# A change to a kernel

A Trainium2 kernel in raw Bass. Each change is traced through the code before it is run; then its result is given, and at the end why.

## The inputs

From the reference program:

~~~python
D_MODEL = 1024
BATCH = 1
SEQ = 512
DEPTH = 1
D_CONV = D_MODEL // 2
CONV_WIDTH = 31
M_INNER = D_MODEL // 2
M_HEADS = 4
M_HEAD_DIM = M_INNER // M_HEADS
QK_CONV_WIDTH = 4
CHUNK = 64
N_GROUPS = 4
E_PER_GROUP = 8
N_EXPERTS = N_GROUPS * E_PER_GROUP
TOP_K = 2
D_EXPERT = D_MODEL // 2
EXPERT_ROWS = 128
RMS_EPS = 1e-6
LN_EPS = 1e-5
IN_WIDTHS = (D_CONV, D_CONV, M_INNER, M_INNER, M_INNER, M_INNER, M_HEADS, M_HEADS, D_MODEL, D_MODEL)
D_IN = 2 * D_CONV + 4 * M_INNER + 2 * M_HEADS + 2 * D_MODEL
DEPTH_2 = 2
N_A_LAYERS = DEPTH_2 // 2
N_B_LAYERS = DEPTH_2 - N_A_LAYERS
A_HEADS = 8
A_DK = 128
A_DV = 128
A_CONV = 4
A_CHUNK = 64
A_QK = A_HEADS * A_DK
A_V = A_HEADS * A_DV
A_IN = 2 * A_QK + 2 * A_V + 2 * A_HEADS
B_HEADS = 16
B_KV_HEADS = 4
B_GROUP = B_HEADS // B_KV_HEADS
B_DH = 64
B_WINDOW = 128
B_BLOCK = 128
FFN_DIM = 2816
FFN_CONV = 3
EPS = 1e-6
_drawn_inputs = setup_inputs
def setup_inputs(seed=0):
    out = dict(first_inputs(seed))
    for name, value in second_inputs(seed + 1).items():
        if name != "x":
            out[name + "_2"] = value
    return out
def setup_inputs(seed=0):
    import zlib
    import numpy as np
    out = dict(_drawn_inputs(seed))
    spreads = {}
    factors = {'g_norm1': 6.671,
     'conv_dw_b': 5.256,
     'conv_ln_g': 8.0,
     'conv_ln_b': 6.669,
     'qk_conv_b': 7.338,
     'm_norm_g': 8.0,
     'g_norm2': 3.239,
     'b_rg': 8.0,
     'b_re': 8.0,
     'kv_norm_2': 3.631,
     'kv_b_2': 3.668,
     'b_norm_2': 6.147,
     'b_b_q_2': 8.0,
     'b_b_o_2': 9.834,
     'f_conv_b_2': 2.992,
     'b_sinks_2': 7.7}
    for name, (base, spread) in spreads.items():
        noise = np.random.default_rng([zlib.crc32(name.encode()), seed]).standard_normal(out[name].shape)
        drawn = base * np.exp(spread * noise) if base else spread * noise
        out[name] = __import__('jax').numpy.asarray(drawn.astype(out[name].dtype))
    for name, factor in factors.items():
        out[name] = (out[name] * factor).astype(out[name].dtype)
    return out
~~~

## The kernel

This version passes the check below. Parts that the changes do not touch are left out, as marked.

~~~python
from contextlib import ExitStack
import numpy as np
import concourse.bass as bass
from concourse import mybir
ALU = mybir.AluOpType
ACT = mybir.ActivationFunctionType
AX = mybir.AxisListType.X
F32 = mybir.dt.float32
F32R = mybir.dt.float32r
I32 = mybir.dt.int32
P = 128
D = 1024
T = 512
KD = D // P
NT = T // P
# ... lines 16 to 19 left out
QTAPS = 4
MH = 4
E = 32
NG = 4
# ... lines 24 to 32 stand in the diff
AH = 16
HD = 64
KVH = 4
FF = 2816
# ... lines 37 to 45 left out
    NVEC += _w
ROWS = [("b_router", NG + E), ("a_gate", 2 * DH), ("kv_b_v", 256), ("sinks", AH)]
ROFF, NROW = {}, 0
for _n, _w in ROWS:
# ... lines 50 to 56 stand in the diff
    NCST += _w
UNITS1 = [f"in{i}" for i in range(10)] + ["conv_out", "m_out", "w_out0", "w_out1"]
UNITS2 = ([f"a_in{i}" for i in range(8)] + ["a_out0", "a_out1"] + [f"up0_{i}" for i in range(FU)]
          + [f"down0_{i}" for i in range(6)] + ["kv", "w_q0", "w_q1", "w_o0", "w_o1"]
# ... lines 61 to 63 left out
UIDX = {n: i for i, n in enumerate(UNITS)}
# ... lines 65 to 100 left out
def build(nc, xt_in, wada, wall, wexp, w_if, w_router, w_ab, vecs, rows, b_if, cst_in, ints, att_bias, out_t):
# ... lines 102 to 105 left out
    with ctx:
# ... lines 107 to 109 left out
        def S(name):
            if name not in sems:
                sems[name] = ctx.enter_context(nc.semaphore(name))
            return sems[name]
        PS = ctx.enter_context(nc.psum_tensor("PS", [P, 8, 512], F32))
# ... lines 115 to 127 left out
        A = sb("A", [P, 59, 512])
# ... lines 129 to 140 left out
        def C(name):
            w = dict(CONSTS)[name]
            return cst[:, COFF[name]:COFF[name] + w]
# ... lines 144 to 146 left out
        ident, ones = C("ident"), C("ones")
# ... lines 148 to 152 left out
        both = sb("both", [P, NG + E])
# ... lines 154 to 157 left out
        blki = sb("blki", [1, 2 * PAIRS_ALL + 1], I32)
        used_r = [0]
        def carve(*dims):
            n = int(np.prod(dims))
            v = A[:, 48:59, :].rearrange("p a b -> p (a b)")[:, used_r[0]:used_r[0] + n]
            used_r[0] += n
            if len(dims) == 2:
                return v.rearrange("p (a b) -> p a b", b=dims[1])
            if len(dims) == 3:
                return v.rearrange("p (a b c) -> p a b c", b=dims[1], c=dims[2])
            return v
        lg = carve(NT, NG + E)
        rs = [carve(NT) for _ in range(14)]
        r4 = [carve(NT, NG) for _ in range(3)]
# ... lines 172 to 178 stand in the diff
        posi = sb("posi", [P, 2, NT], I32)
        rstdT = sb("rstdT", [P, NT])
        wab = sb("wab", [P, KD, 2 * DH])
# ... lines 182 to 212 left out
        o_sum, o_std = [sb(f"o_{n}", [P, NT, DH]) for n in ("sum", "std")]
        l_sum = [A[:, u, :] for u in (24, 25, 26, 27, 28, 29, 54, 55, 56, 57, 58)] + [rstd[:]] + [A[:, u, :] for u in (24, 25, 26, 27)]
        g_last = ab[:, :, 0:DH]
# ... lines 216 to 226 stand in the diff
                if first <= u and u + n <= first + size:
                    return v[:, u - first:u - first + n, :]
        PRODUCTS = 5
        def m_done(i, step):
            return PRODUCTS * i + (step + 1)
        def rwait(eng, sem, value):
            eng.wait_ge(sem, value)
            eng.sem_inc(S("waits"), 1)
        def doubles(eng):
            eng.wait_ge(S("blocks"), 1)
            return eng.value_load(blki[0:1, 2 * PAIRS_ALL:2 * PAIRS_ALL + 1], min_val=DOUBLES_MIN, max_val=DOUBLES_MAX)
# ... lines 238 to 288 left out
        def _(sp):
# ... lines 290 to 323 left out
            def gate_of(q, j, e):
                sp.dma_start(moe_gate[q][j], e[:, 0].rearrange("a p k n -> p (a k) n")).then_inc(S(f"wg{q}{j}"), 16)
            def up_of(j, e):
                sp.dma_start(moe_up[j], e[:, 1].rearrange("a p k n -> p (a k) n")).then_inc(S(f"wu{j}"), 16)
            def down_of(j, e):
                sp.dma_start(moe_dn[j], e[:, 2].rearrange("a p k n -> p (a k) n")).then_inc(S(f"wd{j}"), 16)
# ... lines 330 to 334 left out
            up_of(1, wexp[1:2])
            sp.wait_ge(S("mm"), UNIT_USED["w_out0"])
            gate_of(1, 0, wexp[2:3])
            sp.wait_ge(S("mm"), UNIT_USED["w_out1"])
            down_of(0, wexp[0:1])
            gate_of(1, 1, wexp[3:4])
            for t in range(NT):
                sp.wait_ge(S("ht_ev"), t + 1)
                sp.dma_start(f_tok[t * P:(t + 1) * P, :], A[:, 40 + 2 * t:42 + 2 * t, :].rearrange("p a b -> p (a b)")).then_inc(S("f_tok"), 16)
            sp.wait_ge(S("logits"), 2)
            down_of(1, wexp[1:2])
# ... lines 346 to 370 stand in the diff
                sp.dma_start(ring[:, u % 2], wall[u]).then_inc(S(f"unit{u % 2}"), 16)
            for j in range(2):
                rwait(sp, S(f"sc{j}"), 32 * n + 16 * NT)
            rwait(sp, S("m_pc"), 2 * PRODUCTS * n)
# ... lines 375 to 379 left out
            def load_up(layer):
# ... lines 381 to 383 left out
                with sp.Fori(0, (FU - 3) // 2) as i:
                    for j in range(2):
                        sp.wait_ge(S("mm"), 8 * i + UNIT_USED[UNITS[u0 + j]])
                        sp.dma_start(ring[:, (u0 + j) % 2], wall[bass.ds(2 * i + u0 + 2 + j, 1)].rearrange("a p k n -> p (a k) n")).then_inc(S(f"unit{(u0 + j) % 2}"), 16)
# ... lines 388 to 406 left out
        def _(pe):
# ... lines 408 to 603 left out
            pe.wait_ge(S("asg"), 1)
            every = asg[2].rearrange("p a b -> p (a b)")
            mm(PS[:, 7, 0:NT * E], ones, every, start=True, stop=True)
            mm(PS[:, 6, 0:NT * E], C("tri_strict"), every, start=True, stop=True).then_inc(S("rank"), 1)
            n = doubles(pe)
            pe.wait_ge(S("ht_ev"), NT)
            def rows_T(count):
                for j in range(2):
                    pe.wait_ge(S(f"xg{j}"), count)
                for k in range(KD):
# ... lines 614 to 620 stand in the diff
                    for j in range(2):
                        last = mm(PS[HALF * j:HALF * (j + 1), bank, :], x_main[:, k // 4, (k % 4) * P + HALF * j:(k % 4) * P + HALF * (j + 1)],
                                  w[j][:, k, :], start=k == 0, stop=k == KD - 1)
                last.then_inc(S("m_pc"), 1)
            rows_T(16)
            with pe.Fori(0, n) as d:
                for q in range(2):
                    for j in range(2):
                        pe.wait_ge(S(f"wg{q}{j}"), 16 * d + 16)
                    pe.wait_ge(S("m_x"), 4 * d + (2 * q + 1))
                    main_of(3, moe_gate[q])
                    for j in range(2):
# ... lines 633 to 654 stand in the diff
                    for j in range(2):
                        pe.wait_ge(S(f"wd{j}"), 32 * d + 16 * (q + 1))
                    for half in range(2):
                        for k in range(4):
                            for j in range(2):
                                last = mm(PS[HALF * j:HALF * (j + 1), 6 + half, :], hT_main[:, k * P + HALF * j:k * P + HALF * (j + 1)],
# ... lines 661 to 672 stand in the diff
                for k in range(KD):
                    last = nc.tensor.transpose(PS[:, k, t * P:(t + 1) * P], A[:, 16 + 2 * t + k // 4, (k % 4) * P:(k % 4 + 1) * P], ident)
                    if t == NT - 1:
# ... lines 676 to 776 left out
            def row_sums(c):
                heads(6 * (c % 2), lambda hd: dl[1][:, c, hd:hd + 1].broadcast_to([P, P]), lambda hd: C("tri_incl")).then_inc(S("d_gc"), 1)
# ... lines 779 to 973 left out
        def _(act):
            a_ = nc.scalar.activation
            chain = [0]
            def link(ins):
                chain[0] += 1
                ins.then_inc(S("act"), 1)
                act.wait_ge(S("act"), chain[0])
# ... lines 981 to 983 left out
            def norm(n, between=()):
# ... lines 985 to 998 left out
                inv_sqrt(token_scale if n == 3 else rstd[:], PS[:, NORM_BANK[n], :], 0, 1.0 / (QUARTER * D if n in GROUPED else D)).then_inc(S("std"), 1)
            act.wait_ge(S("small"), 32)
            act.wait_ge(S("eps"), 5)
            a_(sil_rows[:, :, 0:1], V("c", 0, KD).rearrange("p (a b) -> p a b", b=1), ACT.Silu).then_inc(S("eps"), 1)
            a_(silc[:], V("c", 0, KD), ACT.Silu).then_inc(S("eps"), 1)
            norm(0)
            def ada_rows_out(a):
                act.wait_ge(S("ada_row"), a + 1)
                a_(ada_sums(a), PS[:, ada_bank(a), :], ACT.Copy).then_inc(S("ada_ev"), 1)
            def w_hi_in(p):
                if p < PIECES_IN:
# ... lines 1010 to 1013 left out
                    a_(in_hi(p), ring[:, g % 2, :, j * P:(j + 1) * P], ACT.Copy).then_inc(S("w_hi"), 1)
            for a in range(4):
                ada_rows_out(a)
            for k in range(KD):
                act.wait_ge(S("h"), k + 1)
                a_(x_r[:, k, :], h[:, k, :], ACT.Copy).then_inc(S("h_hi"), 1)
# ... lines 1020 to 1029 left out
            for g in range(10):
                for j in range(4):
# ... lines 1032 to 1036 left out
                    a_(A[:, 4 * g + j, :], PS[:, 4 * (g % 2) + j, :], ACT.Copy if g in (0, 2, 3, 4) else ACT.Sigmoid).then_inc(S("ev_act"), 1)
                    if g == 0 and j == 0:
                        ada_rows_out(5)
                    if p == 36:
                        act.wait_ge(S("gT_mm"), 1)
                        a_(A[:, 16:20, :], PS[:, 0:4, :], ACT.Copy).then_inc(S("ev_act"), 1)
                    if p == 37:
                        for n, m in enumerate(HEAD_ORDER):
                            act.wait_ge(S("qk_cv"), n + 1)
                            a_(A[:, 44 + m, :], A[:, 44 + m, :], ACT.Silu).then_inc(S("qk"), 1)
# ... lines 1047 to 1054 left out
            def out_w_hi(q):
# ... lines 1056 to 1058 left out
                    act.wait_ge(S("mm"), out_tile(q - 4))
                a_(out_hi(q), ring[:, slot, ks, cols], ACT.Copy).then_inc(S("w_hi"), 1)
            def last_w_hi(p):
# ... lines 1062 to 1065 left out
                a_(in_hi(p), ring[:, slot, :, (p % 4) * P:(p % 4 + 1) * P], ACT.Copy).then_inc(S("w_hi"), 1)
            act.wait_ge(S("gT_ev"), 1)
            for hd in range(MH):
# ... lines 1069 to 1071 left out
                for s in range(NT):
# ... lines 1073 to 1075 left out
                    if s < NT - 1:
                        a_(A[:, 52 + s, (s + 1) * P:T], A[:, 0, (s + 1) * P:T], ACT.Exp, bias=bias).then_inc(S("ml_w"), 1)
                if hd == 0:
                    for i in range(CT):
                        act.wait_ge(S("cl_n"), i + 1)
                        a_(A[:, 40 + i, :], A[:, 40 + i, :], ACT.Silu, bias=V("conv_ln_b", i)).then_inc(S("ya_in"), 1)
# ... lines 1082 to 1085 left out
                for i in HEAD_INPUTS[hd]:
                    act.wait_ge(S("ya_in"), i + 1)
                    a_(h_r[:, i, :], A[:, 40 + i, :], ACT.Copy).then_inc(S("h_hi"), 1)
# ... lines 1089 to 1102 left out
            for hd in range(MH):
                out_w_hi(8 + hd)
                act.wait_ge(S("hm"), hd + 1)
                a_(hid_r[:, 16 + hd, :], A[:, 8 + hd, :], ACT.Copy).then_inc(S("h_hi"), 1)
            for q in range(12, 16):
                out_w_hi(q)
            for k in range(KD):
# ... lines 1110 to 1112 left out
                a_(merged_hi(k), A[:, 24 + k, :], ACT.Copy).then_inc(S("h_hi"), 1)
# ... lines 1114 to 1120 left out
            a_(lgT, PS[:, 1, :], ACT.Copy).then_inc(S("rexp"), 1)
            for t in range(NT):
                act.wait_ge(S("ht_mm"), t + 1)
                a_(A[:, 40 + 2 * t:42 + 2 * t, :], PS[:, 2 + 2 * (t % 2):4 + 2 * (t % 2), :], ACT.Copy).then_inc(S("ht_ev"), 1)
            act.wait_ge(S("rg"), 1)
            a_(r4[0], r4[0], ACT.Exp).then_inc(S("rexp"), 1)
            act.wait_ge(S("rg"), 2)
            a_(rs[8], rs[8], ACT.Exp).then_inc(S("rexp"), 1)
            n = doubles(act)
            def rows_out(count):
# ... lines 1131 to 1145 stand in the diff
                    act.wait_ge(S("m_pc"), done + m_done(q, 3))
                    rwait(act, S("sc0"), 32 * d + 16 * (q + NT))
# ... lines 1148 to 1155 stand in the diff
                act.wait_ge(S(f"unit{slot}"), 16 * (u // 2 + 1) if load_count is None else load_count)
                if free_count is not None or u > NU1:
                    act.wait_ge(S("mm"), tile_done(u - 1, j) if free_count is None else free_count)
                a_(w_hi_r[:, :, j * P:(j + 1) * P], ring[:, slot, :, j * P:(j + 1) * P], ACT.Copy).then_inc(S("w_hi"), 1)
            def h_hi(ready, count, src=None, dst=None):
                for k in range(KD):
                    act.wait_ge(S(ready), count - KD + k + 1)
                    a_((h_hi_r if dst is None else dst)[:, k, :], h[:, k, :] if src is None else A[:, src + k, :], ACT.Copy).then_inc(S("h_hi"), 1)
            def x_hi(n, gain_name, first=0, dst=h_hi_r, free=None):
                for k in range(KD):
# ... lines 1166 to 1168 left out
                    a_(dst[:, k, :], x[:, k, :], ACT.Identity, scale=V(gain_name, first + k)).then_inc(S("h_hi"), 1)
# ... lines 1170 to 1177 left out
            def sum_out(i):
# ... lines 1179 to 1181 left out
                a_(l_sum[i], PS[:, 4 * ((i // 4 + 1) % 2) + i % 4, :], ACT.Copy).then_inc(S("l_ev"), 1)
            for m in range(24):
# ... lines 1184 to 1204 left out
                a_(u, u, ACT.Silu).then_inc(S("a_silu"), 1)
# ... lines 1206 to 1217 left out
            for g in (6, 7):
                for j in range(4):
# ... lines 1220 to 1223 left out
                    a_(u, u, ACT.Silu).then_inc(S("ev_act"), 1)
# ... lines 1225 to 1235 left out
            for t in range(NT):
                b = 4 * (t % 2)
                act.wait_ge(S("vk_mm"), 2 * t + 1)
                a_(v_tok[t], heads_of(b), ACT.Copy).then_inc(S("vt"), 1)
                act.wait_ge(S("vk_mm"), 2 * t + 2)
                a_(k_tok[t], heads_of(b + 2), ACT.Copy).then_inc(S("kt"), 1)
# ... lines 1242 to 1257 left out
            a_(inv_t[32:64, :, 32:64], inv_t[32:64, :, 0:32], ACT.Copy).then_inc(S("d_la"), 1)
# ... lines 1259 to 1264 left out
            for c in range(NT):
                act.wait_ge(S("d_lm"), NT + c + 1)
                for lo in (0, 64):
                    a_(inv[c][lo:lo + 32, :, lo + 32:lo + 64], PS[lo:lo + 32, 4 + c, 0:256].rearrange("p (a b) -> p a b", b=32), ACT.Copy, scale=-1.0).then_inc(S("d_la"), 1)
            for c in range(NT):
                act.wait_ge(S("d_lm"), 4 * NT + c + 1)
                a_(kw[:, :, c * P:(c + 1) * P], heads_of(2 * (c % 2)), ACT.Copy, scale=-1.0).then_inc(S("d_la"), 1)
# ... lines 1272 to 1281 left out
            def o_hi(c):
                cols = slice(c * P, (c + 1) * P)
                act.wait_ge(S("o"), 2 * c + 2)
                a_(hid_r[:, 0:DH, cols], h[:, :, cols], ACT.Copy).then_inc(S("h_hi"), 2)
# ... lines 1286 to 1389 left out
        def _(dve):
            chain = [0]
            ts, tt, stt, cp = nc.vector.tensor_scalar, nc.vector.tensor_tensor, nc.vector.scalar_tensor_tensor, nc.vector.tensor_copy
            def link(ins):
                chain[0] += 1
                ins.then_inc(S("dve"), 1)
                dve.wait_ge(S("dve"), chain[0])
# ... lines 1397 to 1522 left out
            def out_w_lo(q):
                slot, ks, cols = out_piece(q)
                dve.wait_ge(S("w_hi"), PIECES_IN + q + 1)
                tt(ring_r[:, slot, ks, cols], ring[:, slot, ks, cols], out_hi(q).bitcast(F32), ALU.subtract).then_inc(S("w_lo"), 1)
            def last_w_lo(p):
                slot, cols = unit_slot(f"w_out{p // 4}"), slice((p % 4) * P, (p % 4 + 1) * P)
                dve.wait_ge(S("w_hi"), PIECES_IN + 16 + p + 1)
                tt(ring_r[:, slot, :, cols], ring[:, slot, :, cols], in_hi(p).bitcast(F32), ALU.subtract).then_inc(S("w_lo"), 1)
            def merged_lo(k):
                dve.wait_ge(S("h_hi"), 2 * KD + k + 1)
                tt(a_r(24 + k)[:, 0, :], A[:, 24 + k, :], merged_hi(k).bitcast(F32), ALU.subtract).then_inc(S("h_lo"), 1)
            def head_weights(hd):
                dve.wait_ge(S("ml_s"), s_scores(hd))
                for s in range(NT):
                    dve.wait_ge(S("ml_w"), 7 * hd + min(2 * s + 2, 7))
                    stt(A[:, 52 + s, s * P:T], score_place(s), float(P) ** -0.5, A[:, 52 + s, s * P:T], ALU.mult, ALU.mult).then_inc(S("ml_p"), 1)
# ... lines 1539 to 1547 left out
            for hd in range(MH):
# ... lines 1549 to 1552 left out
                for i in HEAD_INPUTS[hd]:
                    dve.wait_ge(S("h_hi"), KD + i + 1)
                    tt(h_hi_r[:, 2 + i, :], A[:, 40 + i, :], h_r[:, i, :].bitcast(F32), ALU.subtract).then_inc(S("h_lo"), 1)
# ... lines 1556 to 1558 left out
                dve.wait_ge(S("mm"), out_tile(q))
# ... lines 1560 to 1569 left out
            for hd in range(MH):
                dve.wait_ge(S("ml_mu"), hd + 1)
                stt(A[:, 8 + hd, :], PS[:, 4 + hd, :], -1.0 / P, A[:, 8 + hd, :], ALU.mult, ALU.add).then_inc(S("ml_d"), 1)
# ... lines 1573 to 1580 left out
            for hd in range(MH):
                dve.wait_ge(S("h_hi"), KD + CT + hd + 1)
                tt(hid_r[:, 8 + hd, :], A[:, 8 + hd, :], hid_r[:, 16 + hd, :].bitcast(F32), ALU.subtract).then_inc(S("h_lo"), 1)
# ... lines 1584 to 1630 left out
            tt(both[:], ident[:, 0:NG + E], ident[:, HALF:HALF + NG + E], ALU.add).then_inc(S("eps"), 1)
# ... lines 1632 to 1635 left out
            tt(r4[0], lg[:, :, 0:NG], b3(rs[0], NG), ALU.subtract).then_inc(S("rg"), 1)
# ... lines 1637 to 1647 left out
            first_of(r8[4], r8[3], rs[4], "iota8", EPG, r8[1])
            tt(rs[8], rs[4], rs[3], ALU.subtract).then_inc(S("rg"), 1)
            for c in range(2):
                link(tt(four(asg[c]), over_g(r8[2 + 2 * c]), over_e(r4[1]), ALU.mult))
            tt(asg[2], asg[0], asg[1], ALU.add).then_inc(S("asg"), 1)
            def by_expert(v):
                return v.rearrange("p (a b) -> p a b", a=1).broadcast_to([P, NT, E])
            dve.wait_ge(S("rank"), 1)
            in_tile, rank = (PS[:, b, 0:NT * E].rearrange("p (a b) -> p a b", b=E) for b in (7, 6))
            link(nc.vector.memset(asg[5][:, 0, :], 0.0))
            link(cp(asg[5][:, 1, :], in_tile[:, 0, :]))
            for t in range(1, NT):
# ... lines 1660 to 1676 stand in the diff
                link(nc.vector.tensor_reduce(rs[9 + c], asg[4], AX, ALU.add))
                cp(posi[:, c, :], rs[9 + c]).then_inc(S("posi"), 1)
            pend = er[4][0:1, :].rearrange("p (a b) -> p a b", a=1).broadcast_to([1, MORE, E])
            link(tt(blk[0:1], pend, C("iotab")[0:1, :].rearrange("p (a b) -> p a b", b=1).broadcast_to([1, MORE, E]), ALU.is_le))
# ... lines 1681 to 1687 stand in the diff
            link(nc.vector.tensor_reduce(rs[1], r4[0], AX, ALU.add))
            link(nc.vector.reciprocal(rs[2], rs[1]))
            link(ts(rs[5], rs[8], 1.0, None, ALU.add))
            link(nc.vector.reciprocal(rs[6], rs[5]))
            link(tt(wtok[:, 0, :], rs[6], rs[2], ALU.mult))
# ... lines 1693 to 1699 stand in the diff
                for q in range(2):
                    dve.wait_ge(S("m_sg"), 4 * d + (2 * q + 1))
# ... lines 1702 to 1710 stand in the diff
                cols = slice(j * P, (j + 1) * P)
                tt(ring_r[:, slot, :, cols], ring[:, slot, :, cols], w_hi_r[:, :, cols].bitcast(F32), ALU.subtract).then_inc(S("w_lo"), 1)
            for j in range(4):
                w_lo(NU1, j)
            dve.wait_ge(S("small2"), 112)
            link(cp(wab_hi, wab[:]))
            link(tt(wab_lo, wab[:], wab_hi.bitcast(F32), ALU.subtract))
            for t in range(NT):
# ... lines 1719 to 1722 left out
                stt(yy, y2[:, 0:D], wtok[:, 0, t:t + 1], yy, ALU.mult, ALU.add).then_inc(S("y_sum"), 1)
            def a_lo(k):
                dve.wait_ge(S("h_hi"), KD * (1 + MIX_SETS) + k + 1)
                stt(h_r[:, k, :], x[:, k, :], gm[:, 0, k:k + 1], h_hi_r[:, k, :].bitcast(F32), ALU.mult, ALU.subtract).then_inc(S("h_lo"), 1)
            for k in range(KD):
                dve.wait_ge(S("yT"), k + 1)
                stt(x[:, k, :], PS[:, k, :], mod[:, 40 + k:41 + k], x[:, k, :], ALU.mult, ALU.add).then_inc(S("xt"), 1)
# ... lines 1730 to 1735 left out
            def h_lo(src=None):
                for k in range(KD):
                    dve.wait_ge(S("h_hi"), KD * h_sets[0] + k + 1)
                    v, r, top = (h[:, k, :], h_r[:, k, :], h_hi_r[:, k, :]) if src is None else (A[:, src + k, :], top_r[:, k, :], hb_hi_r[:, k, :])
                    tt(r, v, top.bitcast(F32), ALU.subtract).then_inc(S("h_lo"), 1)
                h_sets[0] += 1
            def x_lo(split, ks, gain_name, first=0, dst=h_r, top=h_hi_r, free=None):
                for k in ks:
# ... lines 1744 to 1746 left out
                    stt(dst[:, k, :], x[:, k, :], V(gain_name, first + k), top[:, k, :].bitcast(F32), ALU.mult, ALU.subtract).then_inc(S("h_lo"), 1)
# ... lines 1748 to 1757 left out
            cp(ab_rows, PS[0:2 * DH, 4, :]).then_inc(S("ab_ev"), 1)
# ... lines 1759 to 1766 left out
            for m in range(24):
# ... lines 1768 to 1774 left out
                if m == 8:
# ... lines 1776 to 1781 left out
                    stt(dl[1][:], dl[1][:], -1.0, glast[:].rearrange("p (a b) -> p a b", a=1).broadcast_to([P, NT, DH]), ALU.mult, ALU.mult).then_inc(S("g"), 1)
# ... lines 1783 to 1789 left out
                if m in (20, 21):
                    for i in range(4 * (m - 20), 4 * (m - 20) + 4):
                        dve.wait_ge(S("l_r"), i + 1)
                        stt(A[:, i, :], A[:, i, :], float(P) ** -0.5, l_sum[i], ALU.mult, ALU.mult).then_inc(S("l_n"), 1)
# ... lines 1794 to 1811 left out
            cp(dl[2][:], PS[:, 7, 0:32].rearrange("p (a b) -> p a b", b=DH)).then_inc(S("gc"), 1)
# ... lines 1813 to 1824 left out
            for c in range(NT):
# ... lines 1826 to 1828 left out
                cp(dl[5][:, c, :], attn[c][:, :, P - 1]).then_inc(S("d_dl"), 1)
# ... lines 1830 to 1895 left out
            def ffn(layer, g_up, g_dn):
# ... lines 1897 to 1900 left out
                def unit(u, par, i):
                    done = [0]
                    def flink(ins):
                        done[0] += 1
                        ins.then_inc(S("dve_f"), 1)
                        dve.wait_ge(S("dve_f"), LINKS * u + (LINKS * FU * layer + done[0]))
                    for j in range(4):
# ... lines 1908 to 1918 left out
                        stt(t[:, 2:T], z[:, 0:T - 2], col("f_conv_w", 3 * layer * 2 * FT), t[:, 2:T], ALU.mult, ALU.add).then_inc(S("ev_dve"), 1)
# ... lines 1920 to 1925 left out
                def hidden(tiles):
                    for t in tiles:
                        dve.wait_ge(S("f_hi"), FT * layer + t + 1)
                        tt(hid_r[:, t, :], A[:, t, :], hidden_hi(t).bitcast(F32), ALU.subtract).then_inc(S("f_lo"), 1)
# ... lines 1930 to 1952 left out
            for j in range(4):
# ... lines 1954 to 1957 left out
                if j < 2:
                    link(tt(A[:, 8 + j, :], src, rstd[:], ALU.mult))
                    ts(A[:, 8 + j, :], A[:, 8 + j, :], V("kv_b", j), None, ALU.add).then_inc(S("ev_dve"), 1)
                else:
                    if j == 2:
                        dve.wait_ge(S("rT_mm"), 1)
                        cp(rstdT[:], PS[:, 3, 0:NT]).then_inc(S("rT"), 1)
                        dve.wait_ge(S("rT"), 1)
                    for t in range(2 * j - 4, 2 * j - 2):
                        part = slice(256 * (t % 2), 256 * (t % 2) + 256)
# ... lines 1968 to 1971 left out
            for m in range(2):
                for j in range(4):
# ... lines 1974 to 1977 left out
                    ts(A[:, 4 * m + j, :], A[:, 4 * m + j, :], V("b_b_q", 4 * m + j), float(HD) ** -0.5, ALU.add, ALU.mult).then_inc(S("ev_dve"), 1)
            def maxima(u):
# ... lines 1980 to 1993 left out
                ts(sm[0][:, j, :], sm[3][:, j, :], -1.0, None, ALU.mult).then_inc(S("at_m"), 1)
                tt(sm[2][:, j, :], sink, sm[3][:, j, :], ALU.subtract).then_inc(S("at_m"), 1)
# ... lines 1996 to 2001 left out
            def block_lo(b):
                cols = slice(b * P, (b + 1) * P)
                dve.wait_ge(S("h_hi"), KD * h_sets[0] + 2 * (b + 1))
                tt(h_r[:, :, cols], h[:, :, cols], h_hi_r[:, :, cols].bitcast(F32), ALU.subtract).then_inc(S("h_lo"), 2)
# ... lines 2006 to 2028 left out
        def _(pool):
# ... lines 2030 to 2032 left out
            for t in range(NT):
                for c in range(2):
                    pool.indirect_dma_start(slots, bass.IndirectOffsetOnAxis(ap=posi[:, c, t:t + 1], axis=0),
                                            tok[:, 2 * t + c, :], None).then_inc(S(f"sc{c}"), 16)
            n = doubles(pool)
# ... lines 2038 to 2044 stand in the diff
                pool.indirect_dma_start(xg[j].rearrange("p a b -> p (a b)"), None, f_tok,
                                        bass.IndirectOffsetOnAxis(ap=idx[0:rows_of[j], q, j, 0:1], axis=0), bounds_check=T - 1,
                                        oob_is_err=False).then_inc(S(f"xg{j}"), 16)
            for j in range(2):
                places(0, 0, j)
            for j in range(2):
                rwait(pool, S(f"idx{j}"), 16)
                gather(0, j)
                places(1, 1, j)
            with pool.Fori(0, n) as d:
                for q in range(2):
                    for j in range(2):
                        rwait(pool, S(f"idx{j}"), 32 * d + 16 * (q + 2))
                        rwait(pool, S("m_tr"), 8 * d + (4 * q + j + 1))
                        gather(1 - q, j)
                    for j in range(2):
                        rwait(pool, S(f"sc{j}"), 32 * d + 16 * (q + NT - 1))
                        nc.gpsimd.tensor_copy(sidx[0:rows_of[j], q, j, :], idx[0:rows_of[j], q, j, :]).then_inc(S("sidx"), 1)
                    rwait(pool, S("sidx"), 4 * d + (2 * q + 2))
                    for j in range(2):
                        places(2 * d + (q + 2), q, j)
                    for j in range(2):
                        rwait(pool, S(f"m_y{j}"), 2 * d + (q + 2))
# ... lines 2068 to 2070 left out
            for j in range(2):
                rwait(pool, S(f"xg{j}"), 32 * n + 16)
                rwait(pool, S(f"idx{j}"), 32 * n + 32)
# ... lines 2074 to 2090 left out
def pack(I):
# ... lines 2092 to 2138 left out
               f_conv_b=g["f_conv_b_2"], final_norm=g["final_norm_2"])
    vecs = np.concatenate([feat(np.ascontiguousarray(src[n])) for n, _ in VECS], 1)
    assert vecs.shape == (P, NVEC)
    rows = np.concatenate([g["b_rg"][0], g["b_re"][0], g["a_dt_bias_2"][0], g["a_A_log_2"][0], g["kv_b_2"][256:], g["b_sinks_2"][0]])
# ... lines 2143 to 2153 stand in the diff
    ints = np.concatenate([tokens, none], 1).astype(np.int32)
    dist = p + P - np.arange(2 * P)[None, :]
    slopes = 2.0 ** (-8.0 * np.arange(1, AH + 1, dtype=np.float32) / AH)
    ok = (dist >= 0) & (dist < P)
    att = np.where(ok[:, None, :], -slopes[None, :, None] * dist[:, None, :], NEG).astype(np.float32)
    xt = np.ascontiguousarray(g["x"][0].T.reshape(KD, P, T).transpose(1, 0, 2))
    return dict(xt_in=xt, wada=wada, wall=wall, wexp=we, w_if=wif, w_router=np.ascontiguousarray(wr), w_ab=np.ascontiguousarray(wab),
                vecs=vecs, rows=rows, b_if=np.ascontiguousarray(g["b_if"].reshape(8, 1)), cst_in=cst, ints=ints, att_bias=att)
# ... lines 2162 to 2171 left out
~~~

## The check

Each version is built for the chip and then run in the instruction-level simulator with its race detector on. The run must end, and the outputs must be finite and agree with the reference within bounds. A version can fail by a data race, a semaphore race, a deadlock, NaN or inf, wrong values, a read of memory that it has not written, or a refusal by the build. The simulator fills memory that was never written with NaN and refuses most reads of bytes that still belong to an earlier tile. The race detector takes semaphore waits and drains, with what follows from them, as order. Queue order serves between TensorE's matmuls and transposes, except in the row-tile case below; on another engine it does not order a compute instruction's write after an earlier compute instruction's read, whatever the distance. It also counts as data races, when nothing orders them, two engines on one PSUM bank and 32-partition quadrant, reads included; two matmuls from different row tiles of one tiling mode into one bank and quadrant; and two Pool instructions in which different Q7 cores both read or both write the same 16 partitions, the cores being counted from each operand's start partition. A wait on an engine's compute instruction covers its earlier compute instructions. Most reads of SBUF or PSUM bytes last written under another tensor's name are refused, padding included.

## Change 1, to the kernel above

~~~diff
--- before.py
+++ after.py
@@ -24,9 +24,10 @@
 EPG = 8
 HALF, QUARTER = 64, 32
 CAP = HALF + QUARTER
-PAIR_ROWS = 2 * CAP
+PAIR_ROWS = 2 * HALF + QUARTER
 PAIRS = E // 2
-MORE = 2 * T // (CAP + 1)
+FIXED = 2
+MORE = 2 * (2 * T // (CAP + 1 + HALF + 1))
 PAIRS_ALL = PAIRS + MORE
 SLOT_COLS = -(-(PAIRS_ALL + 2) * PAIR_ROWS // P)
 DH = 8
@@ -50,7 +51,7 @@
     ROFF[_n] = NROW
     NROW += _w
 CONSTS = [("ident", P), ("ones", P), ("after", P), ("tri_strict", P), ("tri_incl", P),
-          ("iota4", NG), ("iota8", EPG), ("iotab", MORE), ("iotae", E), ("slot0", E), ("slot1", E), ("slot2", E)]
+          ("iota4", NG), ("iota8", EPG), ("iotab", MORE), ("iotap", E), ("slot0", E), ("slot2", E)]
 COFF, NCST = {}, 0
 for _n, _w in CONSTS:
     COFF[_n] = NCST
@@ -172,7 +173,7 @@
         r8 = [carve(NT, EPG) for _ in range(5)]
         asg = [carve(NT, E) for _ in range(6)]
         lgT = rstd[:]
-        er = [carve(E) for _ in range(6)]
+        er = [carve(E) for _ in range(8)]
         blk = carve(MORE, E)
         blkf = carve(MORE + 1)
         assert used_r[0] <= 11 * 512
@@ -216,11 +217,11 @@
         token_scale = A[:, 23, :]
         moe_up, moe_dn = [A[:, 0:8], A[:, 32:40]], [A[:, 24:32], h[:]]
         moe_gate = [[A[:, 8:16], A[:, 16:24]], [ring[:, 0], ring[:, 1]]]
-        xg = [A[:, 40:42, :], A[0:HALF, 42:44, :]]
-        x_main, x_rest = A[:, 44:46, :], A[:, 46, :]
-        hid_main, hid_rest = A[:, 47, :], A[0:HALF, 48, :]
-        hT_main, hT_rest = A[:, 49, :], A[:, 50, 0:4 * HALF]
-        yb = [A[:, 51:53, :], A[0:HALF, 53:55, :]]
+        xg = [A[:, 40:42, :], A[0:QUARTER, 42:44, :]]
+        x_main, x_rest = A[:, 44:46, :], A[:, 46, 0:KD * QUARTER]
+        hid_main, hid_rest = A[:, 47, :], A[0:HALF, 48, 0:256]
+        hT_main, hT_rest = A[:, 49, :], A[:, 50, 0:2 * HALF]
+        yb = [A[:, 51:53, :], A[0:QUARTER, 53:55, :]]
         DOUBLES_MIN, DOUBLES_MAX = PAIRS // 2, -(-PAIRS_ALL // 2)
         def a_r(u, n=1):
             for first, size, v in ((0, FT, hid_r), (22, 8, hb_hi_r), (30, 8, w_hi_r), (38, 8, h_hi_r), (46, 13, top_r)):
@@ -346,25 +347,33 @@
             for j in range(2):
                 sp.wait_ge(S("m_pc"), m_done(0, 2))
                 up_of(j, wexp[2 + j:3 + j])
-            for j in range(2):
-                sp.wait_ge(S("m_pc"), m_done(0, 4))
-                down_of(j, wexp[2 + j:3 + j])
             n = doubles(sp)
-            def expert(i, j):
-                e = sp.value_load(blki[0:1, bass.ds(2 * i + j, 1)], min_val=0, max_val=E - 1)
-                return wexp[bass.ds(e, 1)]
+            def experts(pair):
+                return [wexp[bass.ds(sp.value_load(blki[0:1, bass.ds(2 * pair + j, 1)], min_val=0, max_val=E - 1), 1)] for j in range(2)]
+            def downs(es):
+                for j in range(2):
+                    down_of(j, es[j])
+            def gates(q, es):
+                for j in range(2):
+                    gate_of(q, j, es[j])
+            def ups(es):
+                for j in range(2):
+                    up_of(j, es[j])
             with sp.Fori(1, n) as d:
-                for q in range(2):
-                    es = [expert(2 * d + q, j) for j in range(2)]
-                    rwait(sp, S("m_pc"), 2 * PRODUCTS * d + m_done(q - 2, 2))
-                    for j in range(2):
-                        gate_of(q, j, es[j])
-                    rwait(sp, S("m_pc"), 2 * PRODUCTS * d + m_done(q - 1, 2))
-                    for j in range(2):
-                        up_of(j, es[j])
-                    rwait(sp, S("m_pc"), 2 * PRODUCTS * d + m_done(q - 1, 4))
-                    for j in range(2):
-                        down_of(j, es[j])
+                done = 2 * PRODUCTS * d
+                before, first, second = experts(2 * d - 1), experts(2 * d), experts(2 * d + 1)
+                gates(0, first)
+                rwait(sp, S("m_pc"), done + m_done(-2, 4))
+                downs(before)
+                rwait(sp, S("m_pc"), done + m_done(-1, 2))
+                ups(first)
+                gates(1, second)
+                rwait(sp, S("m_pc"), done + m_done(-1, 4))
+                downs(first)
+                rwait(sp, S("m_pc"), done + m_done(0, 2))
+                ups(second)
+            rwait(sp, S("m_y1"), 2 * n)
+            downs(experts(2 * n - 1))
             rwait(sp, S("m_sg"), 4 * n)
             sp.dma_start(wab[:], w_ab).then_inc(S("small2"), 16)
             for u in range(NU1, NU1 + 2):
@@ -614,7 +623,7 @@
                     last = nc.tensor.transpose(PS[:, k // 4, (k % 4) * P:(k % 4 + 1) * P], xg[0][:, k // 4, (k % 4) * P:(k % 4 + 1) * P], ident)
                 last.then_inc(S("m_tr"), 1)
                 for k in range(KD):
-                    last = nc.tensor.transpose(PS[:, 2, k * HALF:(k + 1) * HALF], xg[1][:, k // 4, (k % 4) * P:(k % 4 + 1) * P], ident[0:HALF, 0:HALF])
+                    last = nc.tensor.transpose(PS[:, 2, k * QUARTER:(k + 1) * QUARTER], xg[1][:, k // 4, (k % 4) * P:(k % 4 + 1) * P], ident[0:QUARTER, 0:QUARTER])
                 last.then_inc(S("m_tr"), 1)
             def main_of(bank, w):
                 for k in range(KD):
@@ -633,22 +642,20 @@
                         pe.wait_ge(S(f"wu{j}"), 32 * d + 16 * (q + 1))
                     main_of(4, moe_up)
                     pe.wait_ge(S("m_x"), 4 * d + (2 * q + 2))
-                    pe.wait_ge(S("m_y1"), 2 * d + (q + 1))
                     for k in range(KD):
-                        for part, w in enumerate((moe_gate[q], moe_up)):
-                            for j in range(2):
-                                r = HALF * part + QUARTER * j
-                                last = mm(PS[r:r + QUARTER, 5, :], x_rest[:, k * HALF + QUARTER * j:k * HALF + QUARTER * (j + 1)], w[j][:, k, :],
-                                          start=k == 0, stop=k == KD - 1)
+                        for t in range(4):
+                            w = (moe_gate[q], moe_up)[t // 2][0]
+                            last = mm(PS[QUARTER * t:QUARTER * (t + 1), 5, 0:256], x_rest[:, k * QUARTER:(k + 1) * QUARTER],
+                                      w[:, k, 256 * (t % 2):256 * (t % 2 + 1)], start=k == 0, stop=k == KD - 1)
                     last.then_inc(S("m_pc"), 1)
                     pe.wait_ge(S("m_h"), 4 * d + (2 * q + 1))
                     for k in range(4):
                         last = nc.tensor.transpose(PS[:, 3, k * P:(k + 1) * P], hid_main[:, k * P:(k + 1) * P], ident)
                     last.then_inc(S("m_tr"), 1)
                     rows_T(32 * d + 16 * (q + 2))
-                    pe.wait_ge(S("m_h"), 4 * d + (2 * q + 2))
-                    for k in range(4):
-                        last = nc.tensor.transpose(PS[:, 4, k * P:(k + 1) * P], A[:, 48, k * P:(k + 1) * P], ident)
+                    rwait(pe, S("m_h"), 4 * d + (2 * q + 2))
+                    for k in range(2):
+                        last = nc.tensor.transpose(PS[:, 4, k * HALF:(k + 1) * HALF], hid_rest[:, k * P:(k + 1) * P], ident[0:HALF, 0:HALF])
                     last.then_inc(S("m_tr"), 1)
                     pe.wait_ge(S("m_ht"), 2 * d + (q + 1))
                     pe.wait_ge(S("m_y0"), 2 * d + (q + 1))
@@ -661,12 +668,12 @@
                                           moe_dn[j][:, 4 * half + k, :], start=k == 0, stop=k == 3)
                     last.then_inc(S("m_pc"), 1)
                     pe.wait_ge(S("m_hr"), 2 * d + (q + 1))
+                    pe.wait_ge(S("m_y1"), 2 * d + (q + 1))
                     for k in range(4):
-                        for half in range(2):
-                            for j in range(2):
-                                r = HALF * half + QUARTER * j
-                                last = mm(PS[r:r + QUARTER, 5, :], hT_rest[:, k * HALF + QUARTER * j:k * HALF + QUARTER * (j + 1)],
-                                          moe_dn[j][:, 4 * half + k, :], start=k == 0, stop=k == 3)
+                        at = HALF * (k % 2) + QUARTER * (k // 2)
+                        for t in range(4):
+                            last = mm(PS[QUARTER * t:QUARTER * (t + 1), 5, 256:512], hT_rest[:, at:at + QUARTER],
+                                      moe_dn[0][:, 4 * (t // 2) + k, 256 * (t % 2):256 * (t % 2 + 1)], start=k == 0, stop=k == 3)
                     last.then_inc(S("m_pc"), 1)
             for t in range(NT):
                 pe.wait_ge(S("y_sum"), t + 1)
@@ -1131,15 +1138,16 @@
                 act.wait_ge(S("m_tr"), count)
                 a_(x_main, PS[:, 0:2, :], ACT.Copy).then_inc(S("m_x"), 1)
                 act.wait_ge(S("m_tr"), count + 1)
-                a_(x_rest, PS[:, 2, :], ACT.Copy).then_inc(S("m_x"), 1)
+                a_(x_rest, PS[:, 2, 0:KD * QUARTER], ACT.Copy).then_inc(S("m_x"), 1)
             rows_out(1)
+            act.wait_ge(S("m_y1"), 1)
             with act.Fori(0, n) as d:
                 for q in range(2):
                     done, turned = 2 * PRODUCTS * d, 8 * d
                     act.wait_ge(S("m_pc"), done + m_done(q, 0))
                     a_(hid_main, PS[:, 3, :], ACT.Silu).then_inc(S("m_sg"), 1)
                     act.wait_ge(S("m_pc"), done + m_done(q, 2))
-                    a_(hid_rest, PS[0:HALF, 5, :], ACT.Silu).then_inc(S("m_sg"), 1)
+                    a_(hid_rest, PS[0:HALF, 5, 0:256], ACT.Silu).then_inc(S("m_sg"), 1)
                     act.wait_ge(S("m_tr"), turned + (4 * q + 3))
                     a_(hT_main, PS[:, 3, :], ACT.Copy).then_inc(S("m_ht"), 1)
                     rows_out(turned + (4 * q + 4))
@@ -1148,8 +1156,8 @@
                     a_(yb[0], PS[:, 6:8, :], ACT.Copy).then_inc(S("m_y0"), 1)
                     act.wait_ge(S("m_pc"), done + m_done(q, 4))
                     rwait(act, S("sc1"), 32 * d + 16 * (q + NT))
-                    for half in range(2):
-                        last = a_(yb[1][:, half, :], PS[HALF * half:HALF * (half + 1), 5, :], ACT.Copy)
+                    for t in range(4):
+                        last = a_(yb[1][:, t // 2, 256 * (t % 2):256 * (t % 2 + 1)], PS[QUARTER * t:QUARTER * (t + 1), 5, 256:512], ACT.Copy)
                     last.then_inc(S("m_y1"), 1)
             def w_hi(u, j, load_count=None, free_count=None, slot=None):
                 slot = u % 2 if slot is None else slot
@@ -1660,17 +1668,27 @@
                 link(tt(asg[5][:, t + 1, :] if t + 1 < NT else er[0], asg[5][:, t, :], in_tile[:, t, :], ALU.add))
             link(tt(asg[5], asg[5], rank, ALU.add))
             rank = asg[5]
-            link(ts(er[1], er[0], float(CAP), None, ALU.is_gt))
-            for rows_in in range(CAP + PAIR_ROWS, T, PAIR_ROWS):
-                link(stt(er[1], er[0], float(rows_in), er[1], ALU.is_gt, ALU.add))
+            place = er[2].rearrange("p (a b) -> p a b", b=2)
+            count = er[0].rearrange("p (a b) -> p a b", b=2)
+            link(tt(place[:, :, 0], count[:, :, 1], count[:, :, 0], ALU.is_gt))
+            link(nc.vector.memset(place[:, 0:FIXED, 0], 0.0))
+            link(ts(place[:, :, 1], place[:, :, 0], -1.0, 1.0, ALU.mult, ALU.add))
+            link(ts(er[6], er[2], -float(QUARTER), float(CAP), ALU.mult, ALU.add))
+            link(tt(er[7], er[0], er[6], ALU.subtract))
+            link(ts(er[1], er[7], 0.0, None, ALU.is_gt))
+            for rows_in in range(PAIR_ROWS, T - HALF, PAIR_ROWS):
+                link(stt(er[1], er[7], float(rows_in), er[1], ALU.is_gt, ALU.add))
             link(nc.vector.memset(er[3], 1.0))
             link(nc.vector.tensor_tensor_scan(er[4], er[3], er[1], 0.0, ALU.mult, ALU.add))
             link(tt(er[5], er[4], er[1], ALU.subtract))
             link(stt(er[5], er[5], float(PAIR_ROWS), C("slot2"), ALU.mult, ALU.add))
-            link(tt(asg[3], rank, by_expert(C("slot0")), ALU.add))
-            link(stt(asg[4], rank, float(HALF), by_expert(C("slot1")), ALU.is_ge, ALU.mult))
+            link(stt(er[5], er[2], -float(QUARTER), er[5], ALU.mult, ALU.add))
+            link(stt(er[3], er[2], float(HALF), C("slot0"), ALU.mult, ALU.add))
+            link(tt(asg[3], rank, by_expert(er[3]), ALU.add))
+            link(ts(asg[4], rank, float(HALF), float(HALF), ALU.is_ge, ALU.mult))
             link(tt(asg[3], asg[3], asg[4], ALU.add))
-            link(stt(asg[4], rank, float(CAP), by_expert(er[5]), ALU.is_ge, ALU.mult))
+            link(tt(asg[4], rank, by_expert(er[6]), ALU.is_ge))
+            link(tt(asg[4], asg[4], by_expert(er[5]), ALU.mult))
             link(tt(asg[3], asg[3], asg[4], ALU.add))
             for c in range(2):
                 link(tt(asg[4], asg[3], asg[c], ALU.mult))
@@ -1681,7 +1699,7 @@
             link(nc.vector.tensor_reduce(blkf[0:1, 0:MORE], blk[0:1], AX, ALU.add))
             link(ts(blkf[0:1, 0:MORE], blkf[0:1, 0:MORE], float(E - 1), None, ALU.min))
             link(ts(blkf[0:1, MORE:MORE + 1], er[4][0:1, E - 1:E], 0.5, DOUBLES_MIN + 0.25, ALU.mult, ALU.add))
-            link(cp(blki[0:1, 0:E], C("iotae")[0:1, :]))
+            link(tt(blki[0:1, 0:E], C("iotap")[0:1, :], er[2][0:1, :], ALU.add))
             link(cp(blki[0:1, E:2 * PAIRS_ALL].rearrange("p (a b) -> p a b", b=2), blkf[0:1, 0:MORE].rearrange("p (a b) -> p a b", b=1).broadcast_to([1, MORE, 2])))
             cp(blki[0:1, 2 * PAIRS_ALL:2 * PAIRS_ALL + 1], blkf[0:1, MORE:MORE + 1]).then_inc(S("blocks"), 1)
             dve.wait_ge(S("rexp"), 3)
@@ -1693,7 +1711,6 @@
             link(tt(wtok[:, 1, :], wtok[:, 0, :], rs[8], ALU.mult))
             nc.vector.memset(dl[5][:], 0.0).then_inc(S("m_y0"), 1)
             nc.vector.memset(dl[4][:], 0.0).then_inc(S("m_y1"), 1)
-            nc.vector.memset(A[HALF:P, 48, :], 0.0)
             link(tt(gm[:, 0, :], V("g_final", 0, KD), V("a_norm", 0, KD), ALU.mult))
             n = doubles(dve)
             with dve.Fori(0, n) as d:
@@ -1702,9 +1719,9 @@
                     dve.wait_ge(S("m_pc"), 2 * PRODUCTS * d + m_done(q, 1))
                     tt(hid_main, hid_main, PS[:, 4, :], ALU.mult).then_inc(S("m_h"), 1)
                     dve.wait_ge(S("m_sg"), 4 * d + (2 * q + 2))
-                    tt(hid_rest, hid_rest, PS[HALF:P, 5, :], ALU.mult).then_inc(S("m_h"), 1)
+                    tt(hid_rest, hid_rest, PS[HALF:P, 5, 0:256], ALU.mult).then_inc(S("m_h"), 1)
                     dve.wait_ge(S("m_tr"), 8 * d + (4 * q + 6))
-                    cp(hT_rest.rearrange("p (a b) -> p a b", b=HALF), PS[:, 4, :].rearrange("p (a b) -> p a b", b=P)[:, :, 0:HALF]).then_inc(S("m_hr"), 1)
+                    cp(hT_rest, PS[:, 4, 0:2 * HALF]).then_inc(S("m_hr"), 1)
             def w_lo(u, j, count=None, slot=None):
                 slot = u % 2 if slot is None else slot
                 dve.wait_ge(S("w_hi"), split_count(u, j) if count is None else count)
@@ -2038,7 +2055,7 @@
             for c in range(2):
                 pool.wait_ge(S(f"sc{c}"), 16 * NT)
             pool.wait_ge(S("f_tok"), 16 * NT)
-            rows_of = (P, HALF)
+            rows_of = (P, QUARTER)
             def places(i, q, j):
                 pool.dma_start(idx[0:rows_of[j], q, j, :], slots[bass.ds(PAIR_ROWS * i + P * j, rows_of[j]), :]).then_inc(S(f"idx{j}"), 16)
             def gather(q, j):
@@ -2143,11 +2160,10 @@
     p, f = np.arange(P)[:, None], np.arange(P)[None, :]
     zero = np.zeros((P, 1), np.float32)
     e = np.arange(E)
-    slot0 = PAIR_ROWS * (e // 2) + HALF * (e % 2)
-    slot1 = P - HALF + (QUARTER - HALF) * (e % 2)
-    slot2 = PAIR_ROWS * PAIRS - CAP - slot0 - slot1
+    slot0 = PAIR_ROWS * (e // 2)
+    slot2 = PAIR_ROWS * PAIRS - CAP - HALF - slot0
     cst = np.concatenate([np.eye(P), np.ones((P, P)), np.where(f < p, NEG, 0.0), (p < f) * 1.0, (p <= f) * 1.0,
-                          zero + np.arange(NG), zero + np.arange(EPG), zero + np.arange(MORE), zero + np.arange(E), zero + slot0, zero + slot1, zero + slot2], 1).astype(np.float32)
+                          zero + np.arange(NG), zero + np.arange(EPG), zero + np.arange(MORE), zero + 2 * (e // 2), zero + slot0, zero + slot2], 1).astype(np.float32)
     t = np.arange(P)[:, None, None] + P * np.arange(NT)[None, :, None] + 0 * np.arange(2)[None, None, :]
     tokens = np.stack([t, 2 * t + np.arange(2)], -1).reshape(P, -1)
     none = np.tile(np.array([T, 2 * T], np.int64), (P, SLOT_COLS))
~~~

### Trace

1. The hunks in diff order:
 - Constants: PAIR_ROWS 192→160, FIXED=2, MORE 10→12; `iotap` replaces `iotae`, `slot1` goes.
 - Carve: `er` 6→8, larger `blk`.
 - MoE views: xg[1], x_rest, hid_rest, hT_rest, yb[1] shrink to 32 rest rows.
 - SP: new load order on wg, wu, wd, with waits on m_pc and m_y1.
 - PE: 32-column transposes into bank 2; step 2 writes PS bank 5 cols 0:256 as four column tiles; its m_y1 wait moves to before step 4, which writes bank 5 cols 256:512; bank 4 holds 64-row transposes.
 - ACT: smaller copies, a new m_y1 wait, four yb[1] copies.
 - DVE: new slot arithmetic, swapped blki, memset of A48 removed, smaller hid_rest and hT_rest.
 - Pool: rows_of (128, 32). pack: new constants.

2. Sizes. MORE = 2*(1024//162) = 12, PAIRS_ALL = 28, so n is 8 to 14. The carve total is 144+56+48+160+768+256+384+13 = 1829, under 5632. SLOT_COLS = ceil(30*160/128) = 38, giving 4864 slots. The last `places` is index 2*13+3 = 29, ending at 29*160+128+32 = 4800. Inside.

3. Do 12 extra blocks suffice? A pair needs 97 rows for its larger expert to overflow, and 162 for both. In the two fixed pairs the second expert overflows at 65. Two such (130) leave 894 rows, five pairs at 162 give 10 blocks, total 12, and the remaining 84 rows buy no other. Both fixed pairs full cost 324, leaving 700: four pairs give 8, total 12. One expert's excess is at most 448; thresholds 0, 160 and 320 give 480 rows. Closed.

4. Slots. With p = place and x earlier extra blocks, cap = 96-32p. Rank 70, p=0 gives 160h+70+64 = 160h+134, rest row 6. Rank 10, p=1 gives 160h+74. For rank ≥ cap, the sum becomes 160(16+x)+rank-96+32p, which starts at 0 at rank = cap. `iotap` + place names the larger expert first, and the fixed pairs keep order 0,1,2,3, matching the static `wexp` loads. The cst order matches CONSTS. Values are right, and `er[2]` is fully written because both place columns are written and linked.

5. SP buffers. At d=1, `gates(0, first)` has no wait of its own; the preceding wait m_done(0,2)=3 covers pair 0. At d=2 the previous trip's final wait, 10+3=13, covers pair 2. `downs(before)` waits 10+m_done(-2,4)=5, pair 0 done. `ups(first)` and `gates(1, second)` wait 8, pair 1 step 2. `downs(first)` waits 10, `ups(second)` 13. The last `downs(experts(2*n - 1))` waits m_y1 ≥ 2n: one DVE increment plus 2n-1 pairs, so pair 2n-2 is finished.

6. Deadlock? PE at pair 1 needs wd ≥ 32, supplied at SP's d=1 once m_pc is 5. Pair 2 needs gates, ups and downs released at 3, 8 and 10; PE can reach each without the load it releases. The last pair's downs need only pair 2n-2 evacuated. No cycle.

7. Rest layout. Step 2 has gate halves at partitions 0:32 and 32:64, up halves at 64:96 and 96:128. hid_rest rows 0:32 hold features 0:256, rows 32:64 hold 256:512. Two transposes give columns 64k+r; `at` = 0, 64, 32, 96 selects feature chunks 0, 1, 2, 3. Down tile t uses half t//2 and cols 256*(t%2), which the four ACT copies restore. The removed A48 memset is not needed, since the transpose now reads 64 rows only. The start flags of step 4 clear the bank's bits, but step 2's sums are already complete. Closed.

8. Could ACT's hid_rest in A48 overwrite routing values DVE still reads? `act.wait_ge(S("m_y1"), 1)` before the loop is met only by DVE's memset of dl[4], issued after the linked wtok line. ACT's own m_y1 increments come later. That closes it, and the memset increment is ordered before ACT's.

9. Bank 5 between pairs. After pair 0's step 4, ACT waits `m_pc` ≥ 5 and sc1, then reads `PS[QUARTER * t:QUARTER * (t + 1), 5, 256:512]` over t=0..3, all four quadrants, and raises m_y1 to 2. Does PE wait for that before pair 1's step 2 writes `PS[QUARTER * t:QUARTER * (t + 1), 5, 0:256]`? The old line `pe.wait_ge(S("m_y1"), 2 * d + (q + 1))` stood there; it now stands after step 3, ahead of step 4 only.
 The remaining PE waits between step 4 of pair 0 and step 2 of pair 1 are wg1j ≥ 16, m_x ≥ 3, wuj ≥ 32 and m_x ≥ 4.

10. Does m_x ≥ 4 imply the read? ACT's program order in pair 0 is hid_main, hid_rest, hT_main, `rows_out(turned + (4 * q + 4))`, which raises m_x to 3 and 4, then the wait on step 3, yb[0], the wait on step 4, yb[1]. The m_x increments precede the yb[1] reads, so they prove nothing about them. In fact `rows_T` and `rows_out` for pair 1 must finish around pair 0's step 3.

11. Do the weight semaphores imply it? wg1j ≥ 16 and wuj ≥ 32 for pair 1 come from SP loads released by mm and m_pc = 3. For middle pair 5 (d=2, q=1): gates(1) follows m_pc ≥ 18, ups(second) follows 20+3=23, which is pair 4's step 2. Pair 4's yb[1] read needs m_pc 25. So no chain passes through ACT's later copy. For even pair 6 (d=3), ups need 28, pair 5's step 2, again before pair 5's read. The same holds up to the last pair; only the final downs wait m_y1, and PE reads those after step 2.

12. Are disjoint columns enough? The Trainium skill's PSUM page states that a TensorE write and a ScalarE read in one bank and quadrant collide even at disjoint columns. The cols 0:256 and 256:512 split is within one 2 KiB bank, and both sides touch every quadrant. The detector counts this unordered pair.

13. Other bank 5 uses close: m_h (2q+2) covers DVE's read of the up half, m_sg precedes it for ACT's Silu, and m_hr plus m_y1 guard step 4. Bank 4 is held by the m_h and m_hr waits, bank 2 by the earlier x_rest copy. The scatter lines at 2068 to 2070 are left out, but nothing rests on them.

14. Weighing: routing arithmetic, slots, weight loads and layout hold. The moved m_y1 wait leaves pair p's ACT read of bank 5 unordered with pair p+1's step 2 matmuls, from pair 0 to pair 1 onwards, on every schedule. A data race on a PSUM bank is the expected first failure.

Verdict before the run: it fails with a data race (chance of passing: 6 in 100).

### Result

The version failed with a data race.

~~~text
PsumBankConflict: PSUM bank conflict (core 0): PE WRITE(PS) and the earlier Activation READ(PS) both use PSUM bank 5, partitions 0-31, and nothing orders them: the earlier instruction is Activation instruction #247 and engine PE is only synchronized with Activation instructions through #245.
Prior Instruction I-8417 : ACT Activation out=[dt.float32@A_set+27136:[[30208, 32], [1, 256]]] in=[dt.float32@PS_set+2816:[[4096, 32], [1, 256]], 0, 1, 0] func=ActivationFunctionType.Copy 
Current Instruction I-2596 :  PE Matmult wait:S[m_x]>=R[PE_tmp_2593] out=[dt.float32@PS_set+2560:[[4096, 32], [1, 256]]] in=[dt.float32@ring_set:[[8192, 128], [1, 256]], dt.float32@A_set+23552:[[30208, 128], [1, 32]]] start_tensor_calc=True stop_tensor_calc=False tile_size=(128, 32) tile_position=(0, 0) 
~~~

## Trying a fix

Step 9 found it, and step 12 why split columns do not help. Activation #247 is the first `yb[1]` copy (PS bank 5, partitions 0-31, from column 256); the PE Matmult I-2596 is step 2's `t=0`, `k=0`, with `m_x` reaching only #245. The `m_y1` wait must precede step 2.

~~~diff
--- before.py
+++ after.py
@@ -643,4 +643,5 @@
                     main_of(4, moe_up)
                     pe.wait_ge(S("m_x"), 4 * d + (2 * q + 2))
+                    pe.wait_ge(S("m_y1"), 2 * d + (q + 1))
                     for k in range(KD):
                         for t in range(4):
@@ -669,5 +670,4 @@
                     last.then_inc(S("m_pc"), 1)
                     pe.wait_ge(S("m_hr"), 2 * d + (q + 1))
-                    pe.wait_ge(S("m_y1"), 2 * d + (q + 1))
                     for k in range(4):
                         at = HALF * (k % 2) + QUARTER * (k // 2)
~~~

Before pair p's step 2, `m_y1` at p+1 now covers all four copies of pair p-1, and step 4 stays behind that wait in PE's queue. No cycle appears: those copies need pair p-1's step 4 and scatters of pairs up to p-2. Pair 0 needs only DVE's memset. The remaining risk is a fault that this early stop hid, perhaps in the new SP loads or rest layout; both recount cleanly. Chance of passing: 88 in 100.

The patched version passed the check.

The pass confirms that the moved wait orders the conflicting accesses and that no deadlock follows in this run; it was not run on a chip. The patch cures the fault, giving up only product 2's freedom to start before the previous pair's `yb[1]` copies end. The forecast's "scatters of pairs up to p-2" assumes left-out lines. Calling `rows_out` after those copies would also give the order; that was not tried.

## Why change 1 failed

The deciding rule, from the Trainium skill's PSUM page, is that order between two engines is needed per bank and 32-partition quadrant, not per column. Before the change, PE's wait stood ahead of rest product 2, so bank 5 was evacuated before either product of the next pair wrote it.

A run on a chip could go wrong: the page measures overlapping TensorE writes and ScalarE reads as `PSUM_COLLISION`. Whether they overlap here depends on timing (not run).

The trace in hindsight. The verdict before the run was right, with the true cause; steps 9 to 12 decided it. The recount agrees on 1829 carved columns, 12 extra blocks, a last `places` read that ends at slot 4800 (exclusive), loads at 3, 8, 10 and 13, and pair 5's 18 and 23 against the 25 that pair 4's read needs. The message confirms the missing order for an odd pair. It does not test the slot arithmetic, extra-block bound, weight-load order or rest layout. The patched version keeps those lines, so its pass supports them on the test's inputs.

To carry over. When a change packs two products into different columns of one PSUM bank and moves the wait on the bank's reader, check that each product's write is still ordered after the previous round's read wherever the two share a quadrant, since two engines need order by bank and quadrant, not by column.
